# A change to a kernel

A Trainium2 kernel in Tile for eight cores. Each change is traced through the code before it is run; then its result is given, and at the end why.

## The inputs

From the reference program:

~~~python
D_MODEL = 1024
BATCH = 1
SEQ = 256
DEPTH = 2
GRID_W = 64
CTX_LEN = 256
HEAD_DIM = 64
ATT_Q_HEADS = 8
ATT_KV_HEADS = 2
ATT_WINDOW = 128
ATT_BLOCK = 128
RET_HEADS = 4
RET_CHUNK = 128
RET_K_SCALE = HEAD_DIM ** -0.5
CONV_CH = 256
CONV_WIDTH = 31
ROPE_BASE = 10000.0
ROPE_FREQS = HEAD_DIM // 4
D_ATT = ATT_Q_HEADS * HEAD_DIM
D_RET = RET_HEADS * HEAD_DIM
D_MIX = D_ATT + D_RET + CONV_CH
ATT_KV_W = ATT_KV_HEADS * HEAD_DIM
C_ATT_K = 0
C_ATT_V = C_ATT_K + ATT_KV_W
C_RET_K = C_ATT_V + ATT_KV_W
C_RET_V = C_RET_K + D_RET
KV_COLS = C_RET_V + D_RET
C_ATT_Q = KV_COLS
C_RET_Q = C_ATT_Q + D_ATT
C_RET_G = C_RET_Q + D_RET
C_CONV = C_RET_G + D_RET
IN_COLS = C_CONV + 2 * CONV_CH
D_FF = 2816
N_EXPERTS = 8
TOP_K = 2
D_FF_EXPERT = 3584
N_DENSE = (DEPTH + 1) // 2
N_MOE = DEPTH // 2
EPS = 1e-6
NEG_INF = -1e30
kernel_name = 'hybrid_parallel_heads_dit_block'
~~~

The reference program's inputs, by name, type and shape, before any split over the cores:

~~~text
x: bfloat16 [1, 256, 1024]
c: bfloat16 [1, 1024]
ctx: bfloat16 [1, 256, 1024]
c_ctx: bfloat16 [1024]
ada_w: bfloat16 [2, 1024, 6144]
ada_b: bfloat16 [2, 6144]
norm1_w: bfloat16 [2, 1024]
norm2_w: bfloat16 [2, 1024]
w_in: bfloat16 [2, 1024, 2304]
w_out: bfloat16 [2, 1024, 1024]
q_norm_w: bfloat16 [2, 64]
k_norm_w: bfloat16 [2, 64]
attn_sink: bfloat16 [2, 8]
ret_decay_f: bfloat16 [2, 4]
ret_decay_b: bfloat16 [2, 4]
ret_gn_w: bfloat16 [2, 256]
conv_w: bfloat16 [2, 31, 256]
conv_b: bfloat16 [2, 256]
conv_ln_w: bfloat16 [2, 256]
conv_ln_b: bfloat16 [2, 256]
ffn_w_gate: bfloat16 [1, 1024, 2816]
ffn_w_up: bfloat16 [1, 1024, 2816]
ffn_w_down: bfloat16 [1, 2816, 1024]
router_w: bfloat16 [1, 1024, 8]
moe_w_gate: bfloat16 [1, 8, 1024, 3584]
moe_w_up: bfloat16 [1, 8, 1024, 3584]
moe_w_down: bfloat16 [1, 8, 3584, 1024]
~~~

## The kernel

This version passes the check below. Parts that the changes do not touch are left out, as marked.

~~~python
import math
import numpy as np
import ml_dtypes
import concourse.bass as bass
import concourse.tile as tile
from concourse import mybir
F32, F16, BF, I32, U32 = mybir.dt.float32, mybir.dt.float16, mybir.dt.bfloat16, mybir.dt.int32, mybir.dt.uint32
ALU = mybir.AluOpType
ACT = mybir.ActivationFunctionType
AX = mybir.AxisListType
R8 = ("core_a", "core_b", "hbm")
GROUP = [list(range(8))]
# ... lines 13 to 68 left out
def kernel(tc, ins, outs):
# ... lines 70 to 89 left out
    def load(out, in_, after=None):
# ... lines 91 to 109 left out
        inflight.append((r.ins.name, cost))
# ... lines 111 to 122 left out
    with ExitStack() as stk:
# ... lines 124 to 128 left out
        mp = mid.enter_context(tc.sbuf_pool(name="mp", bufs=1))
# ... lines 130 to 150 left out
        dec = cp.tile([128, 6], BF, name="dec")
# ... lines 152 to 167 left out
        g.dma_start(dec[:, 0:2], ins["ret_decay_f"][:, 0:1].rearrange("l a -> a l").to_broadcast([128, 2]))
        g.dma_start(dec[:, 2:4], ins["ret_decay_b"][:, 0:1].rearrange("l a -> a l").to_broadcast([128, 2]))
        g.dma_start(dec[:, 4:6], ins["attn_sink"][:, 0:1].rearrange("l a -> a l").to_broadcast([128, 2]))
# ... lines 171 to 183 left out
        def load_w(l, lo=0, hi=9, after=None):
# ... lines 185 to 191 left out
            for i_, (dst, src, n) in list(enumerate(segs))[lo:hi]:
                load(w[:, :, dst:dst + n],
                     ins["w_in"][l, :, bass.ds(src, n)].rearrange("(k p) c -> p k c", p=128),
                     after=sent[0] if (l, i_) == (0, 0) else after if i_ == lo else None)
            W[l] = w
        sent = []
# ... lines 198 to 214 left out
        LND = math.log(0.125 / 16.0)
        lnd = cp.tile([128, 1], F32, name="lnd")
        v.memset(lnd[:], LND)
# ... lines 218 to 240 left out
        v.tensor_scalar(cs[:], cs[:], 1.0, None, ALU.add)
# ... lines 242 to 246 left out
        def sums(st):
            junk = mp.tile([128, 1024], BF, tag="B2b", name="junk")
            junk2 = mp.tile([128, 1024], BF, tag="B2c", name="junk2")
# ... lines 250 to 260 left out
        def ada_send(ps, nt, name):
            snd = cp.tile([128, nt * 2], F32, name=f"{name}s")
            sent.append(v.tensor_copy(snd[:], ps[:, 0:2 * nt]))
# ... lines 264 to 282 left out
        for l in range(2):
            for nm, r0 in (("conv_ln_w", 16), ("conv_ln_b", 20)):
                small.append((vecs2[r0 + 2 * l:r0 + 2 * l + 2, :].rearrange("t (r p) -> t r p", p=16),
# ... lines 286 to 296 left out
        Wo = [None, None]
        def load_wo(l, tag, after=None):
            w = wtile([128, 8, 1024], BF, tag, f"Wo{l}")
            j = 0
            for lo, nt in ((768, 2), (0, 4), (512, 2)):
                view = ins["w_out"][l, lo:lo + 128 * nt, :].rearrange("(r t p) c -> t r p c", t=nt, p=16)
                for t in range(nt):
                    load(w[:, j, :], view[t], after=after if j == 1 else None)
                    j += 1
            Wo[l] = w
        load_wo(0, "g3")
        wf = wtile([128, 8 * 704 + 3 * 1024], BF, "g4", "wf")
        wfg = wf[:, 0:5632].rearrange("p (k c) -> p k c", k=8)
        wfd = wf[:, 5632:8704].rearrange("p (k c) -> p k c", k=3)
        pieces(wfg[:, :, 0:352], ins["ffn_w_gate"][0, :, :].rearrange("(k p) c -> p k c", p=128), 4)
        pieces(wfg[:, :, 352:704], ins["ffn_w_up"][0, :, :].rearrange("(k p) c -> p k c", p=128), 4)
        pieces(wfd[:, 0:2, :], ins["ffn_w_down"][0, 0:256, :].rearrange("(k p) c -> p k c", p=128), 2)
        load(wfd[0:96, 2, :], ins["ffn_w_down"][0, 256:352, :])
        load_w(1)
        def modscale(vt, wcol, sc, name):
            m = cp.tile([128, 8, 2], F32, name=name)
            v.scalar_tensor_tensor(m[:], sc, 1.0, vt[:, wcol:wcol + 8].unsqueeze(2).to_broadcast([128, 8, 2]),
                                   ALU.add, ALU.mult)
            return m
        sA1 = [None, None]
        sB1 = [None, None]
        cw4 = cp.tile([62, 128], BF, name="cw4")
        v.tensor_copy(cw4[:].rearrange("p (q c) -> p q c", q=4), cw[:].unsqueeze(1).to_broadcast([62, 4, 32]))
        bcw = bank(BF)
        pe.transpose(bcw[:, 0:62], cw4[:], identb[0:62, 0:62])
        cwT = cp.tile([128, 62], F32, name="cwT")
        v.tensor_copy(cwT[:], bcw[:, 0:62])
        dgs = [None, None]
        def make_diag(l, lo, hi, eng=None, after=None):
            if dgs[l] is None:
                dgs[l] = mp.tile([128, 31, 128], F16, tag="diag", name=f"dg{l}")
            for k in range(lo, hi):
                r = (eng or v).tensor_scalar(dgs[l][:, k, :], identh, cwT[:, l * 31 + k:l * 31 + k + 1], None, ALU.mult)
                if after is not None:
                    tc.add_manual_dep(r.ins, after.ins.name,
                                      mybir.DependencyInfo(mybir.DependencyClass.Sync, mybir.DependencyReason.DATA),
                                      reason="leave the queue to the exchanges")
        hTd = [xp.tile([128, 4, 8, 32], F16, tag=f"hT{q}", name="hTd") for q in range(2)]
        hTa = [xp.tile([128, 4, 8, 32], F16, tag=f"N{q}", name="hTa") for q in range(2)]
        rs = [cp.tile([128, 2], F32, name=f"rs{q}") for q in range(2)]
        dgr = [mp.tile([128, 2, 128], F16, name=f"dgr{q}") for q in range(2)]
        def scales(st):
            rstd(rs[st][:], ss[st][:], 1.0 / 1024, ss[st][:])
            for hf in range(2):
                v.tensor_scalar(dgr[st][:, hf, :], identh, rs[st][:, hf:hf + 1], None, ALU.mult)
        def turn(st):
            for kk in (0, 2, 1, 3):
                b_ = bank()
                pst[st][kk] = b_
                for ki in range(2):
                    for hf in range(2):
                        pe.matmul(b_[:, ki * 256 + hf * 128:ki * 256 + hf * 128 + 128],
                                  xall[st][:, hf, (2 * kk + ki) * 128:(2 * kk + ki + 1) * 128],
                                  dgr[st][:, hf, :], start=True, stop=True)
        def modulate(st, ks=(0, 4, 1, 5, 2, 6, 3, 7)):
            for k in ks:
                src = pst[st][k // 2][:, (k % 2) * 256:(k % 2) * 256 + 256].rearrange("p (r t) -> p r t", t=32)
                if k < 4:
                    v.tensor_scalar(hTd[st][:, k], src, sA1[0][:, k, st:st + 1], sB1[0][:, k, st:st + 1],
                                    ALU.mult, ALU.add)
                else:
                    s.activation(hTa[st][:, k - 4], src, ACT.Identity, bias=sB1[0][:, k, st:st + 1],
                                 scale=sA1[0][:, k, st:st + 1])
        def h0(st, k):
            return (hTd[st][:, k] if k < 4 else hTa[st][:, k - 4]).rearrange("p r t -> p (r t)")
        lg = cp.tile([128, 4], F32, name="lg")
        lt = cp.tile([128, 4], F32, name="lt")
        decf = cp.tile([128, 6], F32, name="decf")
        nsk = cp.tile([128, 2], F32, name="nsk")
# ... lines 371 to 388 stand in the diff
        def decay_ends(l):
# ... lines 390 to 396 stand in the diff
            v.tensor_tensor(D[l][:, 2:4, :].rearrange("p a i -> p (a i)"), e[0][:], e[1][:], ALU.add)
        def decay_own(l):
            t1 = mp.tile([128, 512], F32, tag="B2b", name="dt1")
            v.tensor_scalar(t1[:], diff, nlb[:, l:l + 1], None, ALU.mult)
            v.scalar_tensor_tensor(t1[:], diff, lg[:, l:l + 1], t1[:], ALU.mult, ALU.min)
            return t1
        def decay_exp(l, t1):
            s.activation(D[l][:, 0:2, :].rearrange("p a i -> p (a i)"), t1[:], ACT.Exp, bias=lnd[:])
        TA = cp.tile([128, 2, 2, 2, 64], F16, name="TA")
        TB = cp.tile([128, 2, 2, 2, 64], F16, name="TB")
        def rope_tables(l):
            w_ = qkw[:, l, :, :]
            for hf in range(2):
                v.tensor_tensor(TA[:, l, hf], w_, ropec[:, hf:hf + 1, :].to_broadcast([128, 2, 64]), ALU.mult)
                wsw = w_.rearrange("p q (a h f) -> p q a h f", a=2, h=2)
                so = TB[:, l, hf].rearrange("p q (a h f) -> p q a h f", a=2, h=2)
                sn = ropes[:, hf:hf + 1, :].to_broadcast([128, 2, 64]).rearrange("p q (a h f) -> p q a h f", a=2, h=2)
                for hh in range(2):
                    v.tensor_tensor(so[:, :, :, hh, :], wsw[:, :, :, 1 - hh, :], sn[:, :, :, hh, :], ALU.mult)
        vT2 = cp.tile([128, 28], F32, name="vT2")
        def late_vectors():
            bv2 = bank(BF)
            pe.transpose(bv2[:, 0:28], vecs2[:], identb[0:28, 0:28])
            v.tensor_copy(vT2[:], bv2[:, 0:28])
        xres = cp.tile([128, 2, 8, 32], F32, name="xres0")
        def own_tokens():
            pso = bank(BF)
            for k in range(8):
                pe.transpose(pso[:, k * 64:k * 64 + 64], xown[:, k * 128:k * 128 + 128], identb[0:64, 0:64])
# ... lines 426 to 444 stand in the diff
        modulate(1)
        mixed = []
        def mixer(l, hk, hooks):
            w = W[l]
            last = l == 1
            ns = 1 if last else 2
            N = ns * 256
            T = ns * 32
            sts = (1, 0) if not last else (0,)
            pB, pT, pA = bank(), [bank(), bank()], bank()
            def hook(name):
                if name in hooks:
                    hooks[name]()
            def proj_b(st):
                for k in range(8):
                    pe.matmul(pB[:, st * 256:st * 256 + 256], w[:, k, 384:512], hk(st, k), start=k == 0, stop=k == 7)
            def proj_t(st):
                lo = 64 if last and st else 0
                for hf in range(2):
                    for k in range(8):
                        pe.matmul(pT[st][:, hf * 256 + lo:hf * 256 + 256], hk(st, k)[:, hf * 128:hf * 128 + 128],
                                  w[:, k, lo:256], start=k == 0, stop=k == 7)
            pA2 = bank() if last else pA
            def proj_a(st):
                o = pA2[:, 0:256] if last and st else pA[:, st * 256:st * 256 + 256]
                for k in range(8):
                    pe.matmul(o, w[:, k, 256:384], hk(st, k), start=k == 0, stop=k == 7)
            eg = mp.tile([128, 512], F32, tag="eg", name="eg")
            gs = slice(64, 128)
            pad = pads[l]
            qk = mp.tile([128, 2, 2, 128], F16, tag="qk", name="qk")
            V = mp.tile([128, 2, 2, 128], F16, tag="V", name="V")
            s2 = mp.tile([128, 8], F32, tag="s2", name="s2")
            r2 = mp.tile([128, 8], F32, tag="r2", name="r2")
            pv = [pT[st][:].rearrange("p (h c) -> p h c", h=2) for st in range(2)]
            n_ = [mp.tile([128, 2, 128], F16, tag=f"n{st}", name="n_") for st in range(2)]
            t1 = mp.tile([128, 2, 128], F16, tag="rt1", name="rt1")
            t2 = mp.tile([128, 2, 128], F16, tag="rt2", name="rt2")
            qT = mp.tile([64, 512], F16, tag="qT", name="qT")
            kT = mp.tile([64, 512], F16, tag="kT", name="kT")
            rk = mp.tile([64, 512], F16, tag="rk", name="rk")
            rq = mp.tile([64, 512], F16, tag="rq", name="rq")
            SD = [mp.tile([128, 4, 256], F16, tag="SD", name="SD"), mp.tile([128, 2, 256], F16, tag="SDc", name="SDc")]
            sg = mp.tile([128, 512], F16, tag="sg", name="sg")
            def gate(steps=False):
                def run():
                    s.activation(eg[gs, 0:N], pB[gs, 0:N], ACT.Exp, scale=-1.0)
                    yield
                    s.activation(eg[gs, 0:N], eg[gs, 0:N], ACT.Ln, bias=1.0)
                    yield
                    s.activation(eg[gs, 0:N], eg[gs, 0:N], ACT.Exp, scale=-1.0)
                if steps:
                    return run()
                list(run())
            def conv_in():
                for q in range(2 * ns):
                    st, hf = q // 2, q % 2
                    lo, hi = hf * 128 - 15, hf * 128 + 143
                    a, b = max(lo, 0), min(hi, 256)
                    v.tensor_tensor(pad[q * 32:q * 32 + 32, a - lo:b - lo], pB[0:32, st * 256 + a:st * 256 + b],
                                    eg[96:128, st * 256 + a:st * 256 + b], ALU.mult)
            def gated():
                v.tensor_tensor(sg[64:96, 0:N], eg[64:96, 0:N], pB[64:96, 0:N], ALU.mult)
            def squares(st):
                sq = mp.tile([128, 2, 128], F16, tag=f"sq{st}", name="sq")
                s.activation(sq[:], pv[st][:, :, 0:128], ACT.Square, scale=0.0625)
                v.reduce_sum(s2[:, 4 * st:4 * st + 4], sq[:].rearrange("p h (q d) -> p (h q) d", q=2), axis=AX.X)
            def rms(lo, hi):
                rstd(r2[:, lo:hi], s2[:, lo:hi], 4.0, s2[:, lo:hi])
            def normed(st):
                rb = r2[:, 4 * st:4 * st + 4].rearrange("p (h q) -> p h q", h=2).unsqueeze(3).to_broadcast([128, 2, 2, 64])
                v.tensor_tensor(n_[st][:].rearrange("p h (q d) -> p h q d", q=2),
                                pv[st][:, :, 0:128].rearrange("p h (q d) -> p h q d", q=2), rb, ALU.mult)
            def turned(st):
                if st == 1:
                    v.tensor_tensor(qk[:, 1], n_[1][:], qkw[:, l].rearrange("p q d -> p (q d)").unsqueeze(1).to_broadcast([128, 2, 128]), ALU.mult)
                else:
# ... lines 522 to 527 left out
                    v.tensor_tensor(qk[:, 0], t1[:], t2[:], ALU.add)
# ... lines 529 to 546 left out
            def context_turn():
# ... lines 548 to 551 left out
                v.tensor_scalar(nm[:, 0:2], mx[:, 0:2], -0.125, nsk[:, l:l + 1], ALU.mult, ALU.min)
                warm(2)
            own = []
            def own_scores():
                for hf in range(2):
                    b_ = bank()
                    own.append(b_)
                    off = 128 if hf == 0 else 0
                    pe.matmul(b_[:, 0:256], qT[:, hf * 128:hf * 128 + 128], kT[:, 0:256], start=True, stop=False)
                    pe.matmul(b_[:, off:off + 128], identb, mask0 if hf == 0 else mask1, start=False, stop=True)
            def own_max(hf):
                v.reduce_max(mx[:, hf:hf + 1], own[hf][:, 0:256], axis=AX.X)
            mx = mp.tile([128, 4], F32, tag="mx", name="mx")
            nm = mp.tile([128, 4], F32, tag="nm", name="nm")
            rjobs = {1: [(1, 0), (1, 1)], 0: [(0, 0), (0, 1), (1, 0), (1, 1)]}
            rbank = {}
            def ret_scores(st, pi):
                b_ = bank()
                rbank[(st, pi)] = b_
                for jj in range(2):
                    ks, kh = rjobs[st][pi + jj]
                    pe.matmul(b_[:, jj * 256:jj * 256 + 256], rk[:, ks * 256 + kh * 128:ks * 256 + kh * 128 + 128],
                              rq[:, st * 256:st * 256 + 256], start=True, stop=True)
            def decayed(st, pi):
                v.tensor_tensor(SD[st][:, pi:pi + 2, :], rbank[(st, pi)][:].rearrange("p (a i) -> p a i", a=2),
                                D[l][:, pi:pi + 2, :], ALU.mult)
            def conv():
                pcv = bank()
                np_ = 64 * ns
                for k in range(31):
                    pe.matmul(pcv[0:np_, 0:128], dgs[l][0:np_, k, 0:np_], pad[0:np_, k:k + 128], start=k == 0, stop=k == 30)
                return pcv
            def conv_out(pcv):
                mixc = mp.tile([32, 8, ns, 32], F16, tag="mixc", name="mixc")
                for q in range(2 * ns):
                    st, hf = q // 2, q % 2
                    s.activation(mixc[:, hf * 4:hf * 4 + 4, st, :],
                                 pcv[q * 32:q * 32 + 32, 0:128].rearrange("p (d t) -> p d t", t=32),
                                 ACT.Identity, bias=vT2[q * 32:q * 32 + 32, 26 + l:27 + l])
                mrc = mp.tile([128, 2, T], F16, tag="mrc", name="mrc")
                xchg(mrc[:], mrc[:], mixc[:].rearrange("p d s t -> p d (s t)"), rearrange="R (t p) S f -> S (R p) t f", sizes={"t": 2})
                return mrc
            if last:
                proj_t(0)
                squares(0)
                hook("context_a")
                proj_b(0)
                gate_steps = gate(True)
                next(gate_steps)
                hooks["context_b"](gate_steps)
                proj_a(0)
                warm(5)
                next(gate_steps, None)
                conv_in()
                s.copy(rk[:, 0:256], pA[0:64, 0:256])
                v.tensor_copy(rq[:, 0:256], pA[64:128, 0:256])
                rms(0, 4)
                normed(0)
                turned(0)
                s.copy(V[:, 0], pv[0][:, :, 128:256])
                ret_scores(0, 0)
                pcv = conv()
                decayed(0, 0)
                gated()
                transposed(0)
                mrc = conv_out(pcv)
                proj_t(1)
                own_scores()
                context_keys()
                s.copy(rk[:, 256:512], pA2[0:64, 0:256])
                context_turn()
                ret_scores(0, 2)
                s.copy(V[:, 1], pv[1][:, :, 128:256])
            else:
# ... lines 626 to 661 stand in the diff
            es = mp.tile([128, 4], F32, tag="es", name="es")
            for st in sts:
                nk = 512 if st == 0 else 256
                sb = []
                for hf in range(2) if last else ():
                    b_ = own[hf]
                    pe.matmul(b_[:, 256:512], qT[:, hf * 128:hf * 128 + 128], kT[:, 256:512], start=True, stop=True)
                    v.reduce_max(mx[:, 2 + hf:3 + hf], b_[:, 256:512], axis=AX.X)
                    v.scalar_tensor_tensor(nm[:, hf:hf + 1], mx[:, 2 + hf:3 + hf], -0.125, nm[:, hf:hf + 1], ALU.mult, ALU.min)
                    s.activation(P[st][:, hf, 0:nk], b_[:, 0:nk], ACT.Exp, bias=nm[:, hf:hf + 1], scale=0.125,
                                 accum_out=sm[:, hf:hf + 1])
                for hf in range(2) if not last else ():
                    b_ = bank()
                    sb.append(b_)
                    lhs = qT[:, st * 256 + hf * 128:st * 256 + hf * 128 + 128]
                    if st == 0:
                        pe.matmul(b_[:, 0:512], lhs, kT[:, 0:512], start=True, stop=False)
                        off = 128 if hf == 0 else 0
                        pe.matmul(b_[:, off:off + 128], identb, mask0 if hf == 0 else mask1, start=False, stop=True)
                    else:
                        pe.matmul(b_[:, 0:256], lhs, kT[:, 256:512], start=True, stop=True)
                    c_ = 2 * st + hf
                    v.reduce_max(mx[:, c_:c_ + 1], b_[:, 0:nk], axis=AX.X)
                    v.tensor_scalar(nm[:, c_:c_ + 1], mx[:, c_:c_ + 1], -0.125, nsk[:, l:l + 1], ALU.mult, ALU.min)
                    s.activation(P[st][:, hf, 0:nk], b_[:, 0:nk], ACT.Exp, bias=nm[:, c_:c_ + 1], scale=0.125,
# ... lines 687 to 692 stand in the diff
            pr = bank()
            decayed(0, 2)
            for st in sts:
                for n2, (ks, kh) in enumerate(rjobs[st]):
                    pe.matmul(pr[0:64, st * 256:st * 256 + 256], V[:, ks, kh, 64:128],
                              SD[st][:, n2, :], start=n2 == 0, stop=n2 == len(rjobs[st]) - 1)
            oT = mp.tile([64, 512], F16, tag="oT", name="oT")
            c0 = 0
            c1 = 2 * ns
            s.activation(es[:, c0:c1], nm[:, c0:c1], ACT.Exp, bias=decf[:, 4 + l:5 + l])
            s.copy(oT[:, 0:N], pr[0:64, 0:N])
            v.tensor_tensor(sm[:, c0:c1], sm[:, c0:c1], es[:, c0:c1], ALU.add)
            v.reciprocal(sm[:, c0:c1], sm[:, c0:c1])
            pcn = bank()
            pe.matmul(pcn[:, 0:N], pc[:], oT[:, 0:N], start=True, stop=True)
            rsq = mp.tile([64, 512], BF, tag="rsq", name="rsq")
            s.activation(rsq[:, 0:N], pcn[0:64, 0:N], ACT.Square)
            PT = [mp.tile([128, 4, 256], F16, tag="PT", name="PT"), mp.tile([128, 2, 256], F16, tag="PTc", name="PTc")]
            dr = {}
            for st in sts:
                for hf in range(2):
                    c_ = 2 * st + hf
                    dr[c_] = mp.tile([128, 128], F16, tag=f"dr{c_}", name="dr")
                    v.tensor_scalar(dr[c_][:], identh, sm[:, c_:c_ + 1], None, ALU.mult)
            pm = bank()
            for t in range(2):
                pe.matmul(pm[:, 0:T], onech, mrc[:, t, :], start=t == 0, stop=t == 1)
            cen = mp.tile([128, 2, T], F32, tag="cen", name="cen")
            v.tensor_tensor(cen[:], mrc[:], pm[:, 0:T].unsqueeze(1).to_broadcast([128, 2, T]), ALU.subtract)
            msq = mp.tile([128, 2, T], BF, tag="msq", name="msq")
            s.activation(msq[:], cen[:], ACT.Square)
            pvr = bank()
            first = True
            rr = mp.tile([128, 512], F32, tag="B2b", name="rr")
            for st in sts:
                nk = 512 if st == 0 else 256
                for hf in range(2):
                    bt = bank()
                    for kt in range(nk // 128):
                        pe.matmul(bt[:, kt * 128:kt * 128 + 128], P[st][:, hf, kt * 128:kt * 128 + 128],
                                  dr[2 * st + hf][:], start=True, stop=True)
                    dst = PT[st][:, :, hf * 128:hf * 128 + 128]
                    src = bt[:, 0:nk].rearrange("p (k q) -> p k q", q=128)
                    if hf == 0:
                        s.copy(dst, src)
                    else:
                        v.tensor_copy(dst, src)
                    if first and hf == 0:
                        pe.matmul(pvr[:, 0:N], ones64[0:64, :], rsq[:, 0:N], start=True, stop=True)
                        if not last:
                            first = False
                            rstd(rr[64:96, 0:N], pvr[64:96, 0:N], 1.0, rr[64:96, 0:N], eps=1)
                if last:
                    rstd(rr[64:96, 0:N], pvr[64:96, 0:N], 1.0, rr[64:96, 0:N], eps=1)
            pv2 = bank()
            for t in range(2):
                pe.matmul(pv2[:, 0:T], onec, msq[:, t, :], start=t == 0, stop=t == 1)
            cr = mp.tile([128, T], F32, tag="cr", name="cr")
            rstd(cr[:], pv2[:, 0:T], 1.0, cr[:])
            po = bank()
            mixa = mp.tile([64, 8, ns, 32], F16, tag="mixa", name="mixa")
            for st in sts:
                nt = 4 if st == 0 else 2
                for kt in range(nt):
                    ks, kh = (kt // 2, kt % 2) if st == 0 else (1, kt)
                    pe.matmul(po[0:64, st * 256:st * 256 + 256], V[:, ks, kh, 0:64], PT[st][:, kt, :],
                              start=kt == 0, stop=kt == nt - 1)
            for st in sts:
                lm = s.copy(mixa[:, :, st, :], po[0:64, st * 256:st * 256 + 256].rearrange("p (d t) -> p d t", t=32))
            ry = mp.tile([128, 512], F32, tag="B2c", name="ry")
            v.tensor_tensor(ry[64:96, 0:N], pcn[64:96, 0:N], rr[64:96, 0:N], ALU.mult)
            mixr = mp.tile([128, 8, ns, 32], F16, tag="mixr", name="mixr")
            for st in range(ns):
                v.scalar_tensor_tensor(mixr[64:96, :, st, :],
# ... lines 767 to 771 left out
            for t in range(2):
                v.tensor_scalar(cen[:, t, :], cen[:, t, :], vT2[:, 16 + 2 * l + t:17 + 2 * l + t],
                                vT2[:, 20 + 2 * l + t:21 + 2 * l + t], ALU.mult, ALU.add)
# ... lines 775 to 786 left out
            hook("sent")
            warm(3 if last else 5)
            mixed.append(lm)
            return [mcn[:, 0, :], mcn[:, 1, :]] + [mra[:, t, :] for t in range(4)] + [mrr[:, 0, :], mrr[:, 1, :]]
        def post_mix(l, kt, xres, h2dt, fill=()):
            ns = 1 if l == 1 else 2
            T = ns * 32
            po = bank()
            pe.matmul(po[:, 0:8 * T], identb, zer[:, 0:8 * T], start=True, stop=False)
            for j in range(8):
                for m in range(8):
                    pe.matmul(po[:, m * T:m * T + T], Wo[l][:, j, m * 128:m * 128 + 128], kt[j],
                              start=False, stop=j == 7 and m == 7)
            x1 = mp.tile([128, ns, 8, 32], F32, tag=f"x1{l}", name="x1")
            sq = mp.tile([128, ns, 8, 32], BF, tag="xsq", name="xsq")
            xs = mp.tile([128, ns, 8, 32], h2dt if h2dt == F32 else F16, tag="xs", name="xs")
            h2 = mp.tile([128, ns, 8, 32], h2dt, tag=f"h2{l}", name="h2")
            pov = po[:, 0:8 * T].rearrange("p (m s t) -> p s m t", m=8, s=ns)
            r1 = mp.tile([128, ns, 32], F32, tag="r1", name="r1")
            def first(st):
                v.tensor_tensor(x1[:, st], pov[:, st], G1[l][:, :, st:st + 1].to_broadcast([128, 8, 32]), ALU.mult)
                v.tensor_tensor(x1[:, st], x1[:, st], xres[:, st], ALU.add)
                s.activation(sq[:, st], x1[:, st], ACT.Square)
                v.tensor_tensor(xs[:, st], x1[:, st], sA2[l][:, :, st:st + 1].to_broadcast([128, 8, 32]), ALU.mult)
                pq = bank()
                fill[st]()
                for k in range(8):
                    pe.matmul(pq[:, 0:32], onesd, sq[:, st, k, :], start=k == 0, stop=k == 7)
                rstd(r1[:, st], pq[:, 0:32], 1.0, r1[:, st])
            def by_token():
                v.tensor_tensor(x1[:, 0], pov[:, 0], G1[l][:, :, 0:1].to_broadcast([128, 8, 32]), ALU.mult)
                v.tensor_tensor(x1[:, 0], x1[:, 0], xres[:, 0], ALU.add)
                def even_odd(ap):
                    return ap.rearrange("q k (p t) -> q k t p", t=2)
                def plain(ap):
                    return ap.rearrange("q k (t p) -> q k t p", t=2)
                s.activation(plain(sq[:, 0]), even_odd(x1[:, 0]), ACT.Square)
                v.tensor_tensor(plain(xs[:, 0]), even_odd(x1[:, 0]),
                                sA2[l][:, :, 0:1].unsqueeze(3).to_broadcast([128, 8, 2, 16]), ALU.mult)
                xsb = mp.tile([128, 8, 32], BF, tag="h3b", name="xsb")
                v.tensor_tensor(plain(xsb[:]), even_odd(x1[:, 0]),
                                sA2[l][:, :, 0:1].unsqueeze(3).to_broadcast([128, 8, 2, 16]), ALU.mult)
                x3h = mp.tile([128, 8, 32], F16, tag="x3h", name="x3h")
                s.copy(plain(x3h[:]), even_odd(x1[:, 0]))
                pqt, pl = bank(), bank()
                for k in range(8):
                    pe.matmul(pqt[0:32, 0:1], sq[:, 0, k, :], onesd[:, 0:1], start=k == 0, stop=k == 7)
                for k in range(8):
                    pe.matmul(pl[0:32, 0:8], xs[:, 0, k, :], rtf[:, k, :], start=k == 0, stop=k == 7)
                rt = cp.tile([32, 2], F32, name="rt")
                rstd(rt[:, 1:2], pqt[0:32, 0:1], 1.0, rt[:, 0:1])
                lgt = cp.tile([32, 8], F32, name="lgt")
                mx8 = cp.tile([32, 8], F32, name="mx8")
                ix8 = cp.tile([32, 8], U32, name="ix8")
                v.scalar_tensor_tensor(lgt[:], pl[0:32, 0:8], rt[:, 1:2], rbias[:], ALU.mult, ALU.add)
                v.max(mx8[:], lgt[:])
                v.max_index(ix8[:], mx8[:], lgt[:])
                return x3h, xsb, mx8, ix8, rt
            def second(st):
                v.tensor_tensor(xs[:, st], xs[:, st], r1[:, st].unsqueeze(1).to_broadcast([128, 8, 32]), ALU.mult)
                sb_ = sB2[l][:, :, st:st + 1].to_broadcast([128, 8, 32])
                last_h2.append(v.tensor_tensor(h2[:, st], xs[:, st], sb_, ALU.add))
                xchg(h2T[st][:], h2T[st][:], h2[:, st], repeat="R p k t -> S p R k t")
            if l == 1:
                warm(3)
                return by_token()
            for st in range(ns):
                first(st)
            for st in range(ns):
                second(st)
            return x1, h2
        G1, sB2, sA2, G2 = [None] * 2, [None] * 2, [None] * 2, [None] * 2
        ads = {}
        def start0():
            tokf = cp.tile([128, 2], F32, name="tokf")
            v.tensor_copy(tokf[:], tokid_h)
# ... lines 863 to 876 stand in the diff
            own_tokens()
            ad = ads[0]
# ... lines 879 to 885 stand in the diff
        last_h2 = []
        x1, h2 = post_mix(0, kt0, xres, BF, [lambda: ada_mm(psa, A1, 768, range(3)), lambda: ada_mm(psa, A1, 768, range(3, 6))])
        load_wo(1, "g5", last_h2[0])
        load(rtr[:], ins["router_w"][0, :, :].rearrange("(k p) e -> p k e", p=128))
        load(pg[:], pgd[bass.ds(pid, 1), :, :].rearrange("a p c -> p (a c)"))
        ads[1] = ada_send(psa, 6, "ad1")
        warm(7)
        rope_tables(1)
        decay_sum(1, decay_ends(1))
        decay_exp(1, decay_own(1))
        def vectors1():
            ad = ads[1]
            G1[1], sB2[1], G2[1] = ad[:, 16:24, :], ad[:, 24:32, :], ad[:, 40:48, :]
            sA2[1] = modscale(vT2, 8, ad[:, 32:40, :], "sA21")
            sA1[1] = modscale(vT, 24, ad[:, 8:16, :], "sA11")
            sB1[1] = ad[:, 0:8, :]
        x2 = cp.tile([128, 2, 8, 32], F32, name="x2")
        gus, sgts = {}, {}
        def up_mm(st, j):
            M = 128 if j < 2 else 96
            pgu = gus[(st, j)] = bank()
            for u in range(2):
                for k in range(8):
                    pe.matmul(pgu[0:M, u * 256:u * 256 + 256], wfg[:, k, u * 352 + j * 128:u * 352 + j * 128 + M],
                              h2T[st][:, :, k, :].rearrange("p r t -> p r t"), start=k == 0, stop=k == 7)
        def up_exp(st, j):
            M = 128 if j < 2 else 96
            sgt = sgts[(st, j)] = mp.tile([128, 256], F32, tag=("PTc", "SDc")[(3 * st + j) % 2], name="fs")
            s.activation(sgt[0:M, :], gus[(st, j)][0:M, 0:256], ACT.Exp, scale=-1.0)
            s.activation(sgt[0:M, :], sgt[0:M, :], ACT.Ln, bias=1.0)
            s.activation(sgt[0:M, :], sgt[0:M, :], ACT.Exp, scale=-1.0)
        def up_mul(st, j):
            if st not in facts:
                facts[st] = mp.tile([128, 3, 256], BF, tag=f"P{st}", name="fa")
            act, pgu, sgt = facts[st], gus[(st, j)], sgts[(st, j)]
            M = 128 if j < 2 else 96
            v.tensor_tensor(sgt[0:M, :], pgu[0:M, 0:256], sgt[0:M, :], ALU.mult)
            last_act[0] = v.tensor_tensor(act[0:M, j, :], pgu[0:M, 256:512], sgt[0:M, :], ALU.mult)
        def ffn_up(st, j):
            up_mm(st, j)
            up_exp(st, j)
            up_mul(st, j)
        facts = {}
        last_act = [None]
        def later_diag(lo, hi):
            make_diag(1, lo, hi, g, last_act[0])
        def ffn_down(st, act, ahead=None):
            ys = xp.tile([128, 8, 8, 32], BF, tag=f"X{st}", name="ys")
            pys = [bank() for _ in range(4)] if ahead else None
            def mm(py, m, js):
                for j in js:
                    M = 128 if j < 2 else 96
                    pe.matmul(py[:, (m % 2) * 256:(m % 2) * 256 + 256], wfd[0:M, j, m * 128:m * 128 + 128], act[0:M, j, :],
                              start=j == 0, stop=j == 2)
            if ahead:
                for b in range(4):
                    mm(pys[b], 2 * b, (0, 1))
                ahead()
            for mm_ in range(4):
                py = pys[mm_] if ahead else bank()
                mm(py, 2 * mm_, (2,) if ahead else range(3))
                mm(py, 2 * mm_ + 1, range(3))
                dst = ys[:, :, 2 * mm_:2 * mm_ + 2, :].rearrange("p d m t -> p m d t")
                src = py[:].rearrange("p (m d t) -> p m d t", m=2, t=32)
                if mm_ % 2 == 0:
                    v.tensor_copy(dst, src)
                else:
                    last_act[0] = s.copy(dst, src)
            yr = xp.tile([128, 8, 256], BF, tag=f"N{st}", name="yr")
            xchg(yr[:], yr[:], ys[:].rearrange("p d m t -> p d (m t)"), rearrange="R p S f -> S p R f")
            return yr
        carry = {}
        last_h1 = [None]
# ... lines 959 to 963 left out
        def residual_sum(st, pz):
            zv = pz[:, 0:256].rearrange("p (k t) -> p k t", k=8)
            v.tensor_tensor(x2[:, st], zv, G2[0][:, :, st:st + 1].to_broadcast([128, 8, 32]), ALU.mult)
            v.tensor_tensor(x2[:, st], x2[:, st], x1[:, st], ALU.add)
# ... lines 968 to 976 left out
        def next_norm(st, steps=None):
# ... lines 978 to 988 left out
            last_h1[0] = v.tensor_tensor(h1[:].rearrange("p t k -> p k t"), xs[:], sB1[1][:, :, st:st + 1].to_broadcast([128, 8, 32]), ALU.add)
# ... lines 990 to 992 left out
        make_diag(1, 27, 31)
# ... lines 994 to 1014 left out
        def load_wd(c, pairs, pool, tag, after=None):
# ... lines 1016 to 1020 left out
        def load_pair(c, p_, after=None):
# ... lines 1022 to 1027 left out
        def load_gu(e, hold=None):
            def held(i_):
                return (hold or {}).get(i_)
            if e != 6:
                w_ = wtile([128, 9 if e == 3 else 8, 896], BF, ("g1", "g2", "g3", "g4", "g0", "g5", "", "g1")[e], f"wgu{e}")
                wgu.append(w_)
# ... lines 1034 to 1065 left out
        kt1 = mixer(1, h1f, dict(bias=router_bias, context_a=lambda: residual(1, yr1), context_b=lambda steps: (next_norm(1, steps), later_loads())))
# ... lines 1067 to 1085 left out
        v.tensor_tensor(dm[:, 0:1], mx8[:, 1:2], mx8[:, 0:1], ALU.subtract)
# ... lines 1087 to 1107 left out
        wgu.append(ep.tile([128, 7, 896], BF, name="wgu6"))
# ... lines 1109 to 1118 left out
        v.tensor_tensor(Mb[:], og[:, :, 0], og[:, :, 1], ALU.add)
        v.tensor_scalar(dm[:, 0:1], dm[:, 1:2], 1.0, None, ALU.add)
# ... lines 1121 to 1144 left out
        for t in range(2):
            v.tensor_scalar(Sg[0][t][:], iota_h, dst[:, t, 0:1], None, ALU.is_equal)
            v.scalar_tensor_tensor(Sel[:, t], iota_h, dst[:, t, 1:2], Sg[0][t][:], ALU.is_equal, ALU.add)
# ... lines 1148 to 1166 left out
        for ei, (en, et) in enumerate(zip(eng3, (ET.PE, ET.Activation, ET.DVE))):
# ... lines 1168 to 1176 left out
            if ei == 0:
                for k in range(8):
                    shift_ = sB2[1][:, k, 0:1]
                    if k % 2 == 0:
                        v.tensor_scalar(hsall[:, k * 512:k * 512 + 512], B[k][:], shift_, None, ALU.add)
# ... lines 1182 to 1199 left out
        def gate_up(e):
# ... lines 1201 to 1205 left out
            acts.append(a_)
# ... lines 1207 to 1240 left out
        def combine(i_, c, n):
# ... lines 1242 to 1251 left out
            v.tensor_tensor(ofs[:], pf[:, m0 * 32:(m0 + nm) * 32].rearrange("p (t c) -> p t c", t=2),
                            xres[:, :, m0 * 16:(m0 + nm) * 16], ALU.add)
# ... lines 1254 to 1351 left out
~~~

## The check

Each version is built for the chip and then run in the instruction-level simulator with its race detector on. The run must end, and the outputs must be finite and agree with the reference within bounds. A version can fail by a data race, a semaphore race, a deadlock, NaN or inf, wrong values, a read of memory that it has not written, or a refusal by the build. The simulator fills memory that was never written with NaN and refuses most reads of bytes that still belong to an earlier tile. Tile gives a tile its slot at its first write; tiles of one tag take their slots in the order in which the code first writes them, while other ready work may be reordered; a deadlock over slots is found when the kernel is built.

## Change 1, to the kernel above

~~~diff
--- before.py
+++ after.py
@@ -371,18 +371,18 @@
         nlb = cp.tile([128, 2], F32, name="nlb")
         b256 = cp.tile([128, 4], F32, name="b256")
         def decay_params():
-            v.tensor_copy(decf[:], dec[:])
-            v.tensor_scalar(nsk[:], decf[:, 4:6], -1.0, None, ALU.mult)
-            v.tensor_scalar(lt[:], decf[:, 0:4], -1.0, None, ALU.mult)
-            v.tensor_tensor(lt[:], lt[:], decf[:, 0:4], ALU.max)
-            v.tensor_scalar(lg[:], decf[:, 0:4], 0.0, None, ALU.min)
+            g.tensor_copy(decf[:], dec[:])
+            g.tensor_scalar(nsk[:], decf[:, 4:6], -1.0, None, ALU.mult)
+            g.tensor_scalar(lt[:], decf[:, 0:4], 0.0, 2.0, ALU.max, ALU.mult)
+            g.tensor_tensor(lt[:], lt[:], decf[:, 0:4], ALU.subtract)
+            g.tensor_scalar(lg[:], decf[:, 0:4], 0.0, None, ALU.min)
         def decay_logs():
             s.activation(lt[:], lt[:], ACT.Exp, scale=-1.0)
             s.activation(lt[:], lt[:], ACT.Ln, bias=1.0)
         def decay_lines():
-            v.tensor_tensor(lg[:], lg[:], lt[:], ALU.subtract)
-            v.tensor_scalar(nlb[:], lg[:, 2:4], -1.0, None, ALU.mult)
-            v.tensor_scalar(b256[:], lg[:], 256.0, LND, ALU.mult, ALU.add)
+            g.tensor_tensor(lg[:], lg[:], lt[:], ALU.subtract)
+            g.tensor_scalar(nlb[:], lg[:, 2:4], -1.0, None, ALU.mult)
+            g.tensor_scalar(b256[:], lg[:], 256.0, LND, ALU.mult, ALU.add)
         D = [None, None]
         def decay_tile(l):
             D[l] = mp.tile([128, 4, 256], F16, tag="D", name=f"D{l}")
@@ -390,7 +390,7 @@
             decay_tile(l)
             return [decay_end(l, 0), decay_end(l, 1)]
         def decay_end(l, q):
-            e = mp.tile([128, 512], F32, tag=f"P{q}", name="de")
+            e = mp.tile([128, 512], F32, tag=("B2c", "B2b")[q], name="de")
             s.activation(e[:], diff, ACT.Exp, bias=b256[:, 2 * q + l:2 * q + l + 1], scale=(lg, nlb)[q][:, l:l + 1])
             return e
         def decay_sum(l, e):
@@ -426,19 +426,21 @@
             v.tensor_copy(xres[:].rearrange("p s k t -> p k s t"),
                           pso[:, 0:512].rearrange("p (k s t) -> p k s t", k=8, s=2))
         pst = [[None] * 4, [None] * 4]
-        make_diag(0, 8, 31, g)
+        decay_params()
+        make_diag(0, 8, 12, g)
         warm(2)
         scales(0)
-        decay_params()
-        decay_logs()
         turn(0)
         warm(2)
         sums(1)
-        decay_lines()
         sA1[0] = modscale(vT, 16, ad0a[:, 8:16, :], "sA10")
         sB1[0] = ad0a[:, 0:8, :]
         modulate(0, (0,))
         scales(1)
+        decay_logs()
+        make_diag(0, 12, 16, g)
+        decay_lines()
+        make_diag(0, 16, 31, g)
         modulate(0, (4, 1, 5, 2, 6, 3, 7))
         turn(1)
         warm(2)
@@ -626,36 +628,34 @@
                 hook("tables")
                 proj_t(0)
                 squares(0)
-                hook("start")
                 rms(0, 4)
                 normed(0)
-                hook("end0")
                 turned(0)
                 proj_t(1)
                 squares(1)
                 rms(4, 8)
-                hook("end1")
                 normed(1)
                 turned(1)
                 proj_b(0), proj_b(1)
+                gate()
+                hook("diag")
                 transposed(0)
-                hook("diag")
-                gate()
                 proj_a(0)
+                conv_in()
                 transposed(1)
                 proj_a(1)
-                conv_in()
+                hook("start")
                 s.copy(rk[:], pA[0:64, :])
                 s.copy(rq[:, 0:N], pA[64:128, 0:N])
                 hook("exps")
                 pcv = conv()
+                late_vectors()
                 ret_scores(1, 0)
                 ret_scores(0, 0)
+                decayed(1, 0)
+                mrc = conv_out(pcv)
                 for st in range(2):
                     s.copy(V[:, st], pv[st][:, :, 128:256])
-                late_vectors()
-                decayed(1, 0)
-                mrc = conv_out(pcv)
                 gated()
             P = [mp.tile([128, 2, 512], F16, tag=f"P{st}", name="P") for st in range(ns)]
             sm = mp.tile([128, 4], F32, tag="sm", name="sm")
@@ -687,6 +687,7 @@
                                  accum_out=sm[:, c_:c_ + 1])
                 if st == 1:
                     ret_scores(0, 2)
+                    hook("ends")
                     decayed(0, 0)
                     hook("squared")
             hook("bias")
@@ -863,14 +864,11 @@
             for q in range(2):
                 v.tensor_scalar(df[:, q * 256:q * 256 + 256], iota_h[:, 0:256], tokf[:, q:q + 1], None, ALU.subtract)
             ads["t1"] = decay_own(0)
-        def end0():
+        def exps0():
             decay_tile(0)
-            ads["e"] = [decay_end(0, 0)]
-        def end1():
-            ads["e"].append(decay_end(0, 1))
-        def exps0():
             decay_exp(0, ads["t1"])
-            decay_sum(0, ads["e"])
+        def ends0():
+            decay_sum(0, [decay_end(0, 0), decay_end(0, 1)])
         def squared0():
             ads[0] = ada(A0b, 256, 4, "ad0b")
         def sent0():
@@ -879,7 +877,7 @@
             G1[0], sB2[0] = ad[:, 0:8, :], ad[:, 8:16, :]
             sA2[0] = modscale(vT2, 0, ad[:, 16:24, :], "sA20")
             G2[0] = ad[:, 24:32, :]
-        kt0 = mixer(0, h0, dict(tables=lambda: rope_tables(0), start=start0, end0=end0, end1=end1, diag=lambda: make_diag(0, 0, 8), exps=exps0, squared=squared0, sent=sent0))
+        kt0 = mixer(0, h0, dict(tables=lambda: rope_tables(0), start=start0, diag=lambda: make_diag(0, 0, 8), exps=exps0, ends=ends0, squared=squared0, sent=sent0))
         h2T = [xp.tile([128, 8, 8, 32], BF, tag=f"hT{q}", name="h2T") for q in range(2)]
         hT1 = [xp.tile([128, 8, 32, 8], F16, tag=f"hT{q}", name="hT1") for q in range(2)]
         psa = bank()
~~~

### Trace

1. Hunks in order.
 - 371: `decay_params` and `decay_lines` move from `v` to `g`, and `lt` is formed differently. Tiles: decf, nsk, lt, lg, nlb, b256.
 - 390: the tile `de` leaves tags P0/P1 for B2c (q=0) and B2b (q=1).
 - 426: `decay_params` goes first, `decay_logs` and `decay_lines` go after `scales(1)`, and the g diagonals are cut into 8–12, 12–16 and 16–31.
 - 626: in layer 0's branch `gate`, `diag`, `conv_in`, `start`, `late_vectors`, `decayed(1, 0)`, `conv_out` and the V copies move; hooks end0 and end1 go.
 - 687: new `hook("ends")` in the `st == 1` branch.
 - 863 and 879: closures `exps0` and `ends0`, and the hook dictionary.

2. Arithmetic of `lt`. Old: max(-d, d) = |d|. New: `0.0, 2.0, ALU.max, ALU.mult` gives 2·max(d,0), then minus d. For d=3: 6-3=3. For d=-3: 0+3=3. For d=0: 0. Doubling is exact in fp32, and 2d-d is exactly d. `decay_logs` then takes exp(-|d|) and ln(1+.) as before. The value is unchanged.

3. Are the new operands legal on GpSimd? dec, decf, nsk, lt, lg, nlb and b256 are SBUF tiles from `cp.tile` (dec is BF [128,6], decf F32 [128,6]). The Trainium skill bars GpSimd from PSUM; no operand here is in PSUM. It lists `tensor_copy` and elementwise tensor ops for this engine, and the printed `make_diag` already issues a g `tensor_scalar` form. The immediates 2.0, 256.0 and LND are plain floats. Shapes: `decf[:, 0:4]` against `lt` [128,4], `lg[:, 2:4]` into nlb [128,2], lg into b256 [128,4]. They agree.

4. GpSimd ordering. The skill warns that consecutive Pool instructions do not form a barrier between Q7 cores, so a read of partitions another core wrote is exposed. Does any new pair cross partitions? `lt` write then `lt` read, `lg` write then `nlb` read: every operand starts at partition 0, so core k reads what core k wrote. Read-after-write on the same engine is in any case traced by Tile, which generates all semaphores. Cross-engine: dec arrives by `g.dma_start`, a traced writer; `decay_logs` on `s` reads lt; `decay_lines` reads it back. All are tile accesses with tracked dependencies.

5. Are the decay values written before their first read? Code order: `decay_params`, `scales(0)`, turn, sums, modulate, `scales(1)`, `decay_logs`, `decay_lines`. First users of lg and nlb: `decay_own(0)` in `start0`, inside `mixer(0, ...)`, later. First user of b256: `decay_end` in `ends0`, later. nsk is used in the attention loop and `decf[:, 4 + l:5 + l]` after it. All follow.

6. Diagonals. g covers 8–11, 12–15 and 16–30; the hook `diag` covers 0–7. Together that is 0..30, all 31 taps. `dgs[0]` is made once, at the first call, since `if dgs[l] is None` guards it. `conv()` stands after `hook("diag")`, so each `dgs[l][0:np_, k, 0:np_]` read follows its write. The g order makes the logs' consumer wait behind four diagonals only; ACT's `decay_logs` needs lt from the first g group, which does not depend on any later g work. No cycle forms.

7. Do the B2b and B2c slots with bufs=1 close into a deadlock? Layer 0 chain for B2b: junk of `sums(1)`; t1 (dt1) in `start0`; e[1]; rr. Chain for B2c: junk2; e[0]; ry.
 - t1's last reader is `decay_exp(0, ads["t1"])` in `exps0`, emitted before `ends0`. So e[1]'s first write waits on an earlier instruction.
 - e[0] and e[1] are both read by `decay_sum` inside `ends0`, before `rr` and `ry` are written.
 - In ends0's argument list e[0] is written, then e[1]; they are in different tags, so neither waits for the other.
 - Sizes: junk 1024·2 = 2048 bytes, de 512·4 = 2048, rr 2048. The slot does not grow.

8. Layer 1: `decay_sum(1, decay_ends(1))` is evaluated first: D[1], e[0] in B2c after ry, e[1] in B2b after rr, then the sum. Only then does `decay_exp(1, decay_own(1))` write t1 in B2b, so e[1] is already read. If the two statements had stood in the other order, t1 would still be released by its own decay_exp only afterwards; they do not. Layer 1's rr and ry come later still. Closed by the printed statement order. Other users of these tags in left-out lines cannot be seen.

9. P0/P1: with `de` gone, the tag holds P and later `fa`. `P = [mp.tile(...)]` is first written by the Exp in the loop, where all rows of the slice 0:nk are written (st=1: 256, st=0: 512). PT reads `kt` in range(nk // 128). No unwritten bytes are added.

10. D[0]: `decay_tile(0)` moved into `exps0`; the first write is now `decay_exp` to 0:2. Readers: `decayed(1, 0)` reads D[:,0:2], after `hook("exps")`. `decayed(0, 0)` reads 0:2. `decayed(0, 2)` reads D[:,2:4], after the loop. Writer of 2:4: `ends0`, called at st=1, the first trip of sts=(1, 0). So 2:4 is written before its read. Layer 1 has sts=(0,), so the branch is not entered and the missing hook is harmless; `if name in hooks` guards it anyway.

11. `start` moved after `conv_in`. It writes df and t1. Who reads `diff` earlier? Only the decay functions, all now later: `decay_own(0)` in `start0` itself, then `ends0`. Where df is allocated is left out; layer 1 reads `diff` after the whole mixer, so its contents have to outlive this stretch. `tokf` is read only in the printed loop of `start0`.

12. Gate and conv: `gate()` comes after `proj_b(0), proj_b(1)` and writes eg[64:128]. `conv_in` reads eg[96:128] and pB, after gate. `gated` reads eg[64:96] at the end of the branch. pad is written in `conv_in` and read in `conv()`. rk and rq are copied after `proj_a(1)` and before `ret_scores`. All in order.

13. `late_vectors` now precedes `ret_scores`; `conv_out` reads `vT2[..., 26 + l:27 + l]` after it. V copies follow `conv_out` and precede the `pr` matmuls.

14. Bank order: `late_vectors`' bank now comes second after `pcv` instead of fourth. Held at that stretch: pB (until `gated`), pT[0] and pT[1] (until the V copies), pcv, bv2 and two score banks; pA goes with the rk and rq copies. That is seven, or eight if pA lingers, against eight PSUM banks. bv2 frees at its copy. Does a release of a held bank wait for a later bank? `gated` needs eg and pB only; the V copies need pT only; `conv_out` needs pcv and vT2. None itself reads a score bank. `bank` itself is left out. In the loop, `hook("ends")` takes no PSUM, so `decayed(0, 0)` still frees its bank; the e exponentials on ACT wait for nothing later.

15. Weighing. No printed line leaves a read without its writer, and no slot waits on a later release. The riskiest new access is e[1] of `decay_end(0, 1)` in the B2b slot that held t1; it closes with `decay_exp(0, ads["t1"])` in `exps0`, before `ends0`, and `decay_sum` before `rr`. What remains is a slot or bank cycle through unseen lines. The forecast is a pass.

Verdict before the run: it passes the check (chance of passing: 84 in 100).

### Result

The version passed the check.

## Why change 1 passed

A near version deadlocked:

~~~text
concourse.bass_interp.DeadlockException: Deadlock detected!
Tile de_649 (needed by I-650, InstActivation from kernel.py::81) is waiting for a slot of tag 'P1' of pool 'mp' (bufs=1); all of that tag's slots are held by P_631.
If the tiles on a line above must be live at the same time, raise bufs= for their tag or give some of them another tag.
Core 0, ins I-651, InstTensorTensor from kernel.py::81 deadlocked waiting for instruction I-650, InstActivation from kernel.py::81 to complete in instruction I-651
Core 0, ins I-652, InstTensorTensor from kernel.py::81 deadlocked waiting for instruction I-651, InstTensorTensor from kernel.py::81 to start in instruction I-652
[cut]
~~~

From that version to this one:

~~~diff
--- before.py
+++ after.py
@@ -391,5 +391,5 @@
             return [decay_end(l, 0), decay_end(l, 1)]
         def decay_end(l, q):
-            e = mp.tile([128, 512], F32, tag=f"P{q}", name="de")
+            e = mp.tile([128, 512], F32, tag=("B2c", "B2b")[q], name="de")
             s.activation(e[:], diff, ACT.Exp, bias=b256[:, 2 * q + l:2 * q + l + 1], scale=(lg, nlb)[q][:, l:l + 1])
             return e
~~~

It holds because the new `hook("ends")` writes both `de` tiles into slots already free when the code reaches it. The hook runs in the `st == 1` trip, after the Exp has written `P[1]`. Under the old `tag=f"P{q}"` the second `de` needs tag P1, which `P[1]` holds until the `pe.matmul(bt...)` calls read it.

Those calls also read `dr`, built from `sm[:, c0:c1]`, which needs the `st == 0` Exp that first writes `P[0]`. That write needs tag P0, which the first `de` holds until `decay_sum` reads it, and `decay_sum` also reads the second `de`. That is a cycle. The `pr` matmuls, ahead of those calls in code order, need `decay_sum` too, through `decayed(0, 2)`.

The near version's message names it: `de_649` waits for 'P1', held by `P_631`. I-651 waits for I-650, likely `decay_sum` for the second Exp; I-652 is likely the next vector instruction, `decayed(0, 0)`.

With `("B2c", "B2b")[q]`, the slots' other printed users are done or later: `t1` is read by `decay_exp(0, ads["t1"])` before `ends0`, while `rr` and `ry` are written after the loop.

The earlier kernel could use P0/P1 because `end0`, `end1` and `decay_sum` came before P was written. The stated rule decides: slots go at first write, in code order within a tag, and each of these tags has one.

On a chip. No chip run of this version is shown, and a pass in the simulator leaves that open.

The trace in hindsight. Step 7 decided it: `t1` ends in `exps0`, and both `de` tiles end in `decay_sum` before `rr` and `ry`. The trace did not say why P1 would now fail; step 9 only noted "with `de` gone".

Step 6, "wait behind four diagonals only": `decay_lines` stands behind eight on `g`, taps 8–11 and 12–15.

Step 8, "`t1` would still be released by its own decay_exp": with the statements swapped, `D[1]` would still be None there, because `decay_tile(1)` runs inside `decay_ends(1)`. That order is not run.

Steps 7, 8, 11 and 14 leaned on left-out lines for other B2b/B2c users, `df`, and `bank`. The pass settles those doubts for this build and simulator run.

To carry over. When a hook that writes scratch tiles moves past another tile's first write, list each single-slot tag it uses and check whether the current holder's last reader depends on the hook's own result.
